# A change to a kernel

A Trainium2 kernel in Tile. Each change is traced through the code before it is run; then its result is given, and at the end why.

## The inputs

From the reference program:

~~~python
D_MODEL = 1024
BATCH = 1
SEQ = 2048
DEPTH = 1
GRID_W = 64
CTX_LEN = 256
D_MIX = D_MODEL
RET_HEADS = 4
RET_DK = 128
RET_DV = 128
RET_W = RET_HEADS * RET_DV
RET_CHUNK = 128
ATT_HEADS = 8
ATT_KV_HEADS = 2
ATT_DH = 64
ATT_W = ATT_HEADS * ATT_DH
ATT_BLOCK = 128
WINDOW = 128
ROPE_BASE = 10000.0
EPS = 1e-6
NEG = -1e30
SPLIT_SIZES = (RET_HEADS * RET_DK, RET_HEADS * RET_DK, RET_W, RET_W,
               ATT_W, ATT_KV_HEADS * ATT_DH, ATT_KV_HEADS * ATT_DH, ATT_W)
IN_COLS = 4 * RET_W + 2 * ATT_W + 2 * ATT_KV_HEADS * ATT_DH
kernel_name = "hymba_retention_swa_sink_prefix_dit"
_drawn_inputs = setup_inputs
def setup_inputs(seed: int = 0) -> dict:
    key = jax.random.key(seed)
    ks = jax.random.split(key, 12)
    f32 = jnp.float32
    x = jax.random.normal(ks[0], (BATCH, SEQ, D_MODEL), f32)
    c = jax.random.normal(ks[1], (BATCH, D_MODEL), f32)
    ctx = jax.random.normal(ks[2], (BATCH, CTX_LEN, D_MODEL), f32)
    c_ctx = jax.random.normal(ks[3], (D_MODEL,), f32)
    w_ada = jax.random.normal(ks[4], (DEPTH, D_MODEL, 3 * D_MODEL), f32) * (0.5 * D_MODEL ** -0.5)
    b_ada = jax.random.normal(ks[5], (DEPTH, 3 * D_MODEL), f32) * 0.02
    w_in = jax.random.normal(ks[6], (DEPTH, D_MODEL, IN_COLS), f32) * (D_MODEL ** -0.5)
    base_logit = jnp.log(2.0 ** (5.0 + jnp.arange(RET_HEADS, dtype=f32)) - 1.0)
    ret_decay_logit = base_logit[None, None, :] + 0.1 * jax.random.normal(ks[7], (DEPTH, 2, RET_HEADS), f32)
    ret_gn_w = 1.0 + 0.02 * jax.random.normal(ks[8], (DEPTH, RET_W), f32)
    att_sink = 0.5 * jax.random.normal(ks[9], (DEPTH, ATT_HEADS), f32)
    w_out = jax.random.normal(ks[10], (DEPTH, D_MIX, D_MODEL), f32) * (D_MIX ** -0.5)
    final_norm_w = 1.0 + 0.02 * jax.random.normal(ks[11], (D_MODEL,), f32)
    return {"x": x, "c": c, "ctx": ctx, "c_ctx": c_ctx, "w_ada": w_ada, "b_ada": b_ada,
            "w_in": w_in, "ret_decay_logit": ret_decay_logit, "ret_gn_w": ret_gn_w,
            "att_sink": att_sink, "w_out": w_out, "final_norm_w": final_norm_w}
def setup_inputs(seed=0):
    import zlib
    import numpy as np
    out = dict(_drawn_inputs(seed))
    spreads = {}
    factors = {'ctx': 3.282, 'b_ada': 3.832, 'ret_gn_w': 8.0, 'att_sink': 8.0, 'final_norm_w': 2.826}
    for name, (base, spread) in spreads.items():
        noise = np.random.default_rng([zlib.crc32(name.encode()), seed]).standard_normal(out[name].shape)
        drawn = base * np.exp(spread * noise) if base else spread * noise
        out[name] = __import__('jax').numpy.asarray(drawn.astype(out[name].dtype))
    for name, factor in factors.items():
        out[name] = (out[name] * factor).astype(out[name].dtype)
    return out
~~~

## The kernel

This version passes the check below. Parts that the changes do not touch are left out, as marked.

~~~python
from contextlib import ExitStack, nullcontext
import concourse.bass as bass
import concourse.tile as tile
from concourse import mybir
from concourse.masks import make_identity
from concourse._compat import with_exitstack
F32 = mybir.dt.float32
F32R = mybir.dt.float32r
BF16 = mybir.dt.bfloat16
AF = mybir.ActivationFunctionType
ALU = mybir.AluOpType
PSUM = bass.MemoryType.PSUM
DRAM = bass.MemoryType.DRAM
P = 128
D = 1024
NK = D // P
SEQ = 2048
NB = SEQ // P
CTX = 256
GT = 512
RH = 4
AH = 8
EPS = 1e-6
NEG = -1e30
STEPS = (
    "a0 o0 O T0 r0 o1 a1 N0 T1 r1 o2 V0 U a2 N1 T2 o3 Y V1 o4 a3 N2 T3 o5 V2 q o6 T4 N3 o7 V3 S f V4",
    "a0 o0 O T0 o1 a1 N0 T1 R F0 F1 V0 a2 N1 T2 B V1 o2 a3 N2 T3 o3 V2 o4 T4 r2 N3 o5 V3 o6 V4 o7",
)
FIRST = "T0 Y T1 V0 T2 V1 q T3 V2 T4 G V3 S V4"
# ... lines 30 to 32 left out
def tile_hymba(
# ... lines 34 to 41 left out
    win: bass.AP,
    wout: bass.AP,
    par: bass.AP,
    fnw: bass.AP,
    roper: bass.AP,
    ropea: bass.AP,
    tabs: bass.AP,
    out: bass.AP,
):
    nc = tc.nc
    act, dve, pool, pe = nc.scalar, nc.vector, nc.gpsimd, nc.tensor
    const = ctx.enter_context(tc.tile_pool(name="const", bufs=1))
    dram = ctx.enter_context(tc.tile_pool(name="scratch", bufs=1, space=DRAM))
    d_qkv = dram.tile([NB, P, 3, RH, P], F32, name="d_qkv")
    d_aq = dram.tile([NB, 4, 2, P, P], F32, name="d_aq")
    d_k = dram.tile([2, 2, 64, SEQ + CTX], F32, name="d_k")
    d_v = dram.tile([NB + 2, P, 2, P], F32, name="d_v")
    d_g = dram.tile([NB, P, 2, RH, P], F32, name="d_g")
    d_st = dram.tile([NB, P, 2, RH, P], F32, name="d_st")
    ident = const.tile([P, P], F32, name="ident")
    make_identity(nc, ident)
    ones = const.tile([P, P], F32, name="ones")
    dve.memset(ones, 1.0)
    pr = const.tile([P, 54], F32, name="pr")
    act.dma_start(pr, par)
    nbada = const.tile([P, 24], F32, name="nbada")
    dve.tensor_copy(nbada, pr[:, 24:48])
    dve.tensor_scalar(nbada[:, 8:16], nbada[:, 8:16], 1.0, None, op0=ALU.add)
    lg = const.tile([P, 8], F32, name="lg")
# ... lines 71 to 78 stand in the diff
    eps1 = const.tile([P, 1], F32, name="eps1")
    dve.memset(eps1, EPS)
    hp = ctx.enter_context(tc.tile_pool(name="hp", bufs=4))
    def half(name, shape, dt=F32R):
        return (hx if name[:2] in ("h2", "h0") else hp).tile(shape, dt, tag="half", name=name)
    def halves(name, shape):
        return [half(f"{name}{c}", shape) for c in "hl"]
    def rounded(dst, src, eng="pool"):
        if eng == "pool":
            pool.tensor_scalar(dst, src, 1.0, 0.0, op0=ALU.mult, op1=ALU.add)
        elif eng == "act":
            act.activation(dst, src, AF.Copy)
        else:
            dve.tensor_copy(dst, src)
    def inv_sqrt(dst, src, eps):
        pool.tensor_scalar(dst, src, EPSV[eps], 0.0, op0=ALU.add, op1=ALU.add)
        pool.tensor_tensor(dst, dst, half4[:, 0 : dst.shape[-1]], op=ALU.pow)
        return dst
    p1 = ExitStack()
    wp = p1.enter_context(tc.tile_pool(name="wp", bufs=2))
    hx = p1.enter_context(tc.tile_pool(name="hx", bufs=2))
    tp = p1.enter_context(tc.tile_pool(name="tp", bufs=6))
    pacc = p1.enter_context(tc.tile_pool(name="pacc", bufs=5, space=PSUM))
    pr1 = ExitStack()
    ptp = pr1.enter_context(tc.tile_pool(name="ptp", bufs=3, space=PSUM, side="right"))
    ld = pr1.enter_context(tc.tile_pool(name="ld", bufs=7, side="right"))
    def tmp(name, shape=(P, GT), dt=F32):
        return tp.tile(list(shape), dt, tag="t", name=name)
    rsm = p1.enter_context(tc.tile_pool(name="rsm", bufs=2))
    acc2 = const.tile([P, NK, 2, 2], F32, name="acc2")
    mod = const.tile([P, NK, 2, 2], F32, name="mod")
    def lnexp():
        tc.keep_in_program_order(act.preload_act_table_set("natural_log_exp_and_others"))
    def load_x(src, n, name):
        tiles = []
        per = min(NK, 1024 // n)
        for i in range(NK // per):
            t = ld.tile([P, per, n], F32, tag="ld", name=f"{name}_{i}")
# ... lines 117 to 119 left out
    PE = {}
    class Stats:
        def __init__(self, n, name):
            self.n, self.nt, self.name = n, n // P, name
        def by_column(self, x, room):
# ... lines 125 to 127 left out
            dve.tensor_tensor(room[0], room[0], room[1], op=ALU.add)
            dve.tensor_tensor(room[0][:, 0:2], room[0][:, 0:2], room[0][:, 2:4], op=ALU.add)
            dve.tensor_tensor(room[0][:, 0], room[0][:, 0], room[0][:, 1], op=ALU.add)
# ... lines 131 to 133 left out
        def by_row(self, pl, tag, b0):
            self.ss = rsm.tile([P, 4], F32, tag="ss", name=f"ss_{self.name}")[:, : self.nt]
            for t in range(self.nt):
                x = pl.tile([P, D], F32, tag=tag, name=f"xr_{self.name}_{t}")
                nc.sync.dma_start(x, xn[(b0 + t) * P : (b0 + t + 1) * P, :])
                act.activation(x, x, AF.Square, accum_out=self.ss[:, t : t + 1])
        def roots(self):
            r = self.r = rsm.tile([P, 2, 4], F32, tag="rs", name=f"r_{self.name}")
            act.activation(r[:, 1, : self.nt], self.ss, AF.Identity, bias=eps1, scale=1.0 / D)
            pool.tensor_tensor(r[:, 0, : self.nt], r[:, 1, : self.nt], half4[:, : self.nt], op=ALU.pow)
            self.dg = tmp(f"dg_{self.name}")[:, : self.n]
            for t in range(self.nt):
                dst, rt = self.dg[:, t * P : (t + 1) * P], r[:, 0, t : t + 1]
                PE["diag"] = act.activation(dst, ident, AF.Copy, scale=rt)
# ... lines 148 to 152 left out
    def silu_row(t, i):
        nc.sync.dma_start(t[0:1], crow[i : i + 1])
        for n in range(2):
            s = slice(n * GT, (n + 1) * GT)
# ... lines 157 to 160 left out
    def weigh(w, row, a):
        return dve.scalar_tensor_tensor(w, w, 1.0, row, op0=ALU.mult, op1=ALU.mult, accum_out=a)
    def behind(i):
        return tc.issue_after(i.ins) if i else nullcontext()
    def ada(pl, tag, row, kc, which, after=(None, None)):
        for j in range(2):
            w = pl.tile([P, D], F32, tag=tag, name=f"wss{which}_{kc}_{j}")
# ... lines 168 to 170 left out
        dve.tensor_tensor(mod[:, kc, which], acc2[:, kc, which], nbada[:, kc:16:8], op=ALU.add)
    def modulate(x, r, which, ht, k):
        shk, sck = mod[:, k, which, 0:1], mod[:, k, which, 1:2]
        PE["scaled"] = dve.scalar_tensor_tensor(x, x, sck, r, op0=ALU.mult, op1=ALU.mult)
        PE["high"] = act.activation(ht[0][:, k, :], x, AF.Identity, bias=shk)
        return dve.scalar_tensor_tensor(ht[1][:, k, :], x, shk, ht[0][:, k, :], op0=ALU.add, op1=ALU.subtract)
    H = {}
    def prep(g):
# ... lines 179 to 181 left out
        def rows():
            r = st.spread()
            H[g] = halves(f"h{g}", [P, NK, GT])
            for k in range(NK):
                modulate(xk[k], r, 0, H[g], k)
        return lambda: None, st.roots, rows
    def prep_ctx():
        xk = [ctx_x[:, k, :] for k in range(NK)]
        st = Stats(CTX, "xc")
        def begin():
            nc.sync.dma_start(ctx_x, ctxt)
            st.by_column(ctx_x, [ld.tile([P, 4, CTX], F32, tag="ld", name=f"sqc{i}") for i in range(2)])
            silu_row(row1, 1)
        def column(k):
            if k == 0:
                r = st.spread()
                for x in xk:
                    dve.tensor_tensor(x, x, r, op=ALU.mult)
            ada(ld, "ld", row1, k, 1)
            x = xk[k]
            act.activation(x, x, AF.Identity, bias=mod[:, k, 1, 0:1], scale=mod[:, k, 1, 1:2])
            rounded(hc[0][:, k, :], x, "act")
            dve.tensor_tensor(hc[1][:, k, :], x, hc[0][:, k, :], op=ALU.subtract)
        return [begin, lambda: (st.roots(), decays())] + [lambda k=k: column(k) for k in range(NK)]
    def decays():
        lnexp()
        t8 = tmp("t8", (P, 8))
        dve.scalar_tensor_tensor(t8, pr[:, 0:8], -1.0, pr[:, 0:8], op0=ALU.mult, op1=ALU.max)
        e8 = tmp("e8", (P, 8))
        act.activation(e8, t8, AF.Exp, scale=-1.0)
        u8 = tmp("u8", (P, 8))
        dve.tensor_scalar(u8, e8, 1.0, None, op0=ALU.add)
        d8 = tmp("d8", (P, 8))
        dve.tensor_scalar(d8, u8, 1.0, None, op0=ALU.subtract)
        dve.tensor_tensor(d8, e8, d8, op=ALU.subtract)
        q8 = tmp("q8", (P, 8))
        dve.reciprocal(q8, u8)
        dve.tensor_tensor(d8, d8, q8, op=ALU.mult)
        act.activation(u8, u8, AF.Ln)
# ... lines 221 to 228 stand in the diff
                act.activation(wdec[:, 2 * h + dr : 2 * h + dr + 1], pr[:, 48 + dr : 49 + dr], AF.Exp, scale=lc)
                for t in range(2):
                    o = 8 * t + 2 * h + dr
                    e = 50 + 2 * t + dr
                    act.activation(wctx[:, o : o + 1], pr[:, e : e + 1], AF.Exp, scale=lc)
        act.activation(gC, lg, AF.Exp, scale=float(P))
    def fine_rows(name):
        rows = [tmp(f"wr_{name}f{i}", (P, 2, 256)) for i in range(4)]
        for i in range(4):
            nc.sync.dma_start(rows[i], win[CHUNKS.index(name)][:, 2 * i : 2 * i + 2, :])
        return rows
    def load_w(name, uid, parts=(0, 1), w=None, fine=None, hi="pool"):
        ci = CHUNKS.index(name)
        if w is None:
            w = wp.tile([P, 2, NK, 256], F32R, tag="w", name=f"w_{uid}")
        for i in parts:
            if not fine:
                raw = ld.tile([P, 4, 256], F32, tag="ld", name=f"wr_{uid}_{i}")
                nc.sync.dma_start(raw, win[ci][:, 4 * i : 4 * i + 4, :])
            for j in range(2):
                ks = slice(4 * i + 2 * j, 4 * i + 2 * j + 2)
# ... lines 250 to 254 left out
                dve.tensor_tensor(w[:, 1, ks, :], r2, w[:, 0, ks, :], op=ALU.subtract)
        return w
    PASSES = ((0, 0), (0, 1), (1, 0))
    def cols_by_tok(w, c0, ht, n, name, side=False, at={}, pin=False):
        ps = (ptp if side else pacc).tile([P, GT], F32, tag="tp" if side else "acc", name=name)[:, :n]
        for k in range(NK):
            for f in at.get(k, ()):
                f()
            with tc.issue_after(PE["S"].ins) if pin else nullcontext():
                for i, (a, b) in enumerate(PASSES):
                    pe.matmul(
                        ps,
                        w[:, a, k, c0 : c0 + P],
# ... lines 268 to 272 left out
    def tok_by_cols(w, ht, t, name):
        ps = pacc.tile([P, GT], F32, tag="acc", name=name)[:, :256]
        for k in range(NK):
            for i, (a, b) in enumerate(PASSES):
# ... lines 277 to 284 left out
    def rope(p1_, p2_, tab, name):
        c, s = tab[:, 0, :], tab[:, 1, :]
        m = [tmp(f"m{i}_{name}") for i in range(4)]
        dve.tensor_tensor(m[0], p1_, c, op=ALU.mult)
        dve.tensor_tensor(m[1], p2_, s, op=ALU.mult)
        dve.tensor_tensor(m[2], p1_, s, op=ALU.mult)
        dve.tensor_tensor(m[3], p2_, c, op=ALU.mult)
        dve.tensor_tensor(m[0], m[0], m[1], op=ALU.subtract)
        dve.tensor_tensor(m[2], m[2], m[3], op=ALU.add)
        return m[0], m[2]
    def split(src, name, n=GT, np_=P):
        hi = tmp(f"hi_{name}", dt=F32R)[:np_, :n]
        lo = tmp(f"lo_{name}", dt=F32R)[:np_, :n]
        rounded(hi, src, "act")
        dve.tensor_tensor(lo, src, hi, op=ALU.subtract)
# ... lines 300 to 322 left out
    def background(n=1):
        for _ in range(min(n, len(spare))):
# ... lines 325 to 328 left out
    def do_rk(pair, g, ps, kind):
# ... lines 330 to 332 left out
        if kind == "rk":
            kn = kp.tile([P, 2, 4, 2, 2, 64], F32R, tag="kn", name=f"kn{pair}{g}", bufs=1)
            KN[(pair, g)] = kn
            later.append(lambda: key_rows(pair, g, y, kn))
    def key_rows(pair, g, y, kn):
            for bp in range(2):
                pt = ptp.tile([P, 2, 2, 2, 64], F32, tag="tp", name=f"pk{pair}{g}{bp}")
                for bb in range(2):
                    for half in range(2):
                        t0 = (2 * bp + bb) * P
                        pe.transpose(
                            pt[:, bb, half].rearrange("p h d -> p (h d)"), y[half][:, t0 : t0 + P], ident
                        )
                for bb in range(2):
                    hi, lo = (kn[:, i, 2 * bp + bb].rearrange("p h s d -> p s h d") for i in range(2))
                    act.activation(hi, pt[:, bb], AF.Copy)
                    dve.tensor_tensor(lo, pt[:, bb], hi, op=ALU.subtract)
    def weighted(src, wcol, pair, base, tag, name, fine):
        vw = [up.tile([P, 2, 2, P], F32R if fine else F32, tag=f"vw{i}", name=f"{name}{i}") for i in ((0, 1) if fine else (tag,))]
        for hh in range(2):
            x = src[:, hh * P : (hh + 1) * P]
            for dr in range(2):
                o = base + 2 * (2 * pair + hh) + dr
                w = wcol[:, o : o + 1]
                act.activation(vw[0][:, hh, dr, :], x, AF.Copy, scale=w)
# ... lines 358 to 399 left out
    def ctx_rk(pair, w):
        ck = kp.tile([P, 2, 2, 2, 64], F32, tag="ck", name=f"ck{pair}", bufs=1)
        for t in range(2):
            ps = tok_by_cols(w, hc, t, f"crk{pair}{t}")
            flush()
            act.activation(
                ck[:, t].rearrange("p h s d -> p s h d"), ps.rearrange("p (s h d) -> p s h d", s=2, h=2), AF.Copy
# ... lines 407 to 415 left out
    def ctx_states(pair, vws):
# ... lines 417 to 426 left out
        rb = up.tile([P, 2, P], F32, tag="rb", name=f"rb{pair}_i", bufs=3)
# ... lines 428 to 430 left out
    sfw = const.tile([P, RH, P], F32, name="sfw")
    def store_k(y, half, c0, n, name):
        for kv in range(2):
            for hl in range(2):
                nc.sync.dma_start(
                    d_k[kv, hl, 32 * half : 32 * half + 32, c0 : c0 + n],
                    y[hl][32 * kv : 32 * kv + 32, :].bitcast(F32),
                )
    def store_v(vt, n, b0, name):
        for t in range(n // P):
            pt = ptp.tile([P, GT], F32, tag="tp", name=f"pv{name}{t}")[:, :P]
            pe.transpose(pt, vt[:, t * P : (t + 1) * P], ident)
            vv = up.tile([P, 2, 2, 64], F32R, tag="vv", name=f"vv{name}{t}")
            src = pt.rearrange("p (v d) -> p v d", v=2)
            act.activation(vv[:, :, 0, :], src, AF.Copy)
            dve.tensor_tensor(vv[:, :, 1, :], src, vv[:, :, 0, :], op=ALU.subtract)
            nc.sync.dma_start(d_v[b0 + t], vv.rearrange("p v s d -> p v (s d)").bitcast(F32))
    def do_kv(g, w):
        pk = cols_by_tok(w, 0, H[g], GT, f"ak{g}")
# ... lines 450 to 452 left out
        m = [tmp(f"m{i}_{name}")[:64] for i in range(4)]
        dve.tensor_tensor(m[0], pk[0:64], tab[0:64, 0, :], op=ALU.mult)
        dve.tensor_tensor(m[1], pk[64:128], tab[64:128, 1, :], op=ALU.mult)
        dve.tensor_tensor(m[2], pk[0:64], tab[0:64, 1, :], op=ALU.mult)
        dve.tensor_tensor(m[3], pk[64:128], tab[64:128, 0, :], op=ALU.mult)
        dve.tensor_tensor(m[0], m[0], m[1], op=ALU.subtract)
        dve.tensor_tensor(m[2], m[2], m[3], op=ALU.add)
        for half in range(2):
            store_k(split(m[2 * half], f"{name}{half}", np_=64), half, g * GT, GT, name)
        pv = cols_by_tok(w, P, H[g], GT, f"av{g}")
        vt = tmp(f"vt{g}")
        act.activation(vt, pv, AF.Copy)
        later.append(lambda: store_v(vt, GT, 4 * g, f"x{g}"))
    def ctx_kv(w):
        pk = cols_by_tok(w, 0, hc, CTX, "cak")
        flush()
        for half in range(2):
            kt = tmp(f"ck{half}")[:64, :CTX]
            act.activation(kt, pk[64 * half : 64 * half + 64], AF.Copy)
            store_k(split(kt, f"ck{half}", n=CTX, np_=64), half, SEQ, CTX, "ck")
        pv = cols_by_tok(w, P, hc, CTX, "cav")
        vt = tmp("vtc")[:, :CTX]
        act.activation(vt, pv, AF.Copy)
        later.append(lambda: store_v(vt, CTX, NB, "c"))
    def do_aq(gq, g, ps):
        y = rope(ps[0], ps[1], rope_tab("a", g), f"aq{gq}{g}")
        for half in range(2):
            sp = split(y[half], f"aq{gq}{g}{half}")
            for hl in range(2):
                nc.sync.dma_start(
                    d_aq[4 * g : 4 * g + 4, 2 * hl + half, gq].rearrange("b p t -> p b t"),
                    sp[hl].rearrange("p (b t) -> p b t", b=4).bitcast(F32),
                )
    def do_gate(which, idx, g, ps, pin=False, t=None):
        t = tmp(f"g{which}{idx}{g}") if t is None else t
# ... lines 488 to 496 left out
    gcol = const.tile([P, NK], F32, name="gcol")
    def gate_columns():
        def begin():
            silu_row(row2, 0)
        def column(k):
            wg = ld.tile([P, D], F32, tag="ld", name=f"wgt{k}")
            nc.sync.dma_start(wg, wgt[k])
            weigh(wg, row2, gcol[:, k : k + 1])
            if k == NK - 1:
                dve.tensor_tensor(gcol, gcol, nbada[:, 16:24], op=ALU.add)
        return [begin] + [lambda k=k: column(k) for k in range(NK)]
    def gate_row():
        gbc = ld.tile([P, D], F32, tag="ld", name="gbc")
        for k in range(NK):
            dg = tmp(f"dg{k}")[:, :P]
            dve.tensor_scalar(dg, ident, gcol[:, k : k + 1], None, op0=ALU.mult)
# ... lines 513 to 516 left out
    def wout_rows(i):
        rows = []
        for k in range(4):
            kk = 4 * i + k
            f = ld.tile([P, D], F32, tag="ld", name=f"wf{kk}")
            nc.sync.dma_start(f, wout[kk])
            dve.scalar_tensor_tensor(
                f, f, pr[:, 16 + kk : 17 + kk], wbits["gbc"], op0=ALU.mult, op1=ALU.mult
            )
            rows.append(f)
        return rows
    def wout_split(i, rows):
        wt = halves(f"wg{i}", [P, 4, D])
        for k, f in enumerate(rows):
            for n in range(2):
                s = slice(n * GT, (n + 1) * GT)
                rounded(wt[0][:, k, s], f[:, s])
# ... lines 534 to 559 stand in the diff
            nc.sync.dma_start(QKV[b], d_qkv[b])
    def load_st(b):
        if b < NB:
            ST[b] = l2.tile([P, 2, RH, P], F32, tag="st", name=f"st{b}")
            nc.sync.dma_start(ST[b], d_st[b])
    def load_gr(b):
        if b >= NB:
            return
        GR[b] = l2.tile([P, RH, P], F32, tag="gr", name=f"gr{b}")
        nc.sync.dma_start(GR[b], d_g[b, :, 0])
    def load_first():
        e = wp.tile([P, 8, RH, P], F32, tag="w", name="first")
        QKV[0], ST[0], RT[0] = e[:, 0:3], e[:, 3:5], (e[:, 5:7], e[:, 7])
        nc.sync.dma_start(QKV[0], d_qkv[0])
        nc.sync.dma_start(ST[0], d_st[0])
# ... lines 575 to 585 stand in the diff
    def load_late(b):
        if b >= NB:
            return
        tiles_late(b)
        if b:
            nc.sync.dma_start(GA[b], d_g[b, :, 1])
        else:
# ... lines 593 to 623 stand in the diff
            m4[:, 1, j : j + 1], m4[:, 0, j : j + 1], -0.125, nsink[:, h : h + 1], op0=ALU.mult, op1=ALU.min
        )
        act.activation(
            pb[:, j, 0 : n + 1], pb[:, j, 0 : n + 1], AF.Exp, bias=m4[:, 1, j : j + 1], scale=0.125,
# ... lines 628 to 634 stand in the diff
            pb[:, j, 0:n], pb[:, j, 0:n], m4[:, 2, j : j + 1], 0.0, op0=ALU.mult, op1=ALU.add
        )
    BANKS = {"o": 1, "z": 2, "t": 3}
    def bank(name, tag="t", shape=(P, RH, P)):
        return (pwr if tag == "o" else pw).tile(list(shape), F32, tag=tag, name=name, bufs=BANKS[tag])
    def ret_queries(b):
        if b:
            RT[b] = (
                s1.tile([P, 2, RH, P], F32, tag="qd", name=f"qd{b}", bufs=1),
                s2.tile([P, RH, P], F32, tag="sd", name=f"sd{b}", bufs=1),
            )
        with behind(PE["norm"] if b > 1 else None):
            for dr in range(2):
                pool.tensor_tensor(RT[b][0][:, dr], QKV[b][:, 0], C2["decq"][:, dr], op=ALU.mult)
    def ret_scores(b):
        q, kT = QKV[b][:, 0], QKV[b][:, 1]
# ... lines 651 to 654 left out
        dve.tensor_tensor(sd, ps, C2["dmat"], op=ALU.mult)
    def ret_values(b):
        qd, sd = RT[b]
        rf, st, v = RF[b], ST[b], QKV[b][:, 2]
        py = bank(f"y{b}", "t" if b else "o")
# ... lines 660 to 663 left out
        act.activation(sd, py, AF.Copy)
    def ret_moments(b):
        qd, sd = RT[b]
        small = (lambda n, w: s2.tile([P, RH, w], F32, tag=n, name=f"{n}{b}")) if b else (lambda n, w: tmp(n, (P, RH, w)))
# ... lines 668 to 672 left out
    def ret_norm(b):
        _, sd, mv, ra = RT[b]
        ra = ra.rearrange("p h i -> p i h")
        rs = inv_sqrt(ra[:, 0], mv[:, :, 1], 1)
        dve.scalar_tensor_tensor(ra[:, 1], mv[:, :, 0], -1.0, rs, op0=ALU.mult, op1=ALU.mult)
        RT[b] = (RT[b][0], sd, rs, ra)
    def ret_rows(b, heads, behind=None):
        _, sd, rs, ra = RT[b]
        with tc.issue_after(behind.ins) if behind else nullcontext():
            for h in heads:
                act.activation(sd[:, h, :], sd[:, h, :], AF.Identity, bias=ra[:, 1, h : h + 1], scale=rs[:, h : h + 1])
    def ret_state(b):
        rf, st = RF[b], ST[b]
        nf = st[:, 0] if b else rf
        with behind(PE["low"] if b else None):
            for h in range(RH):
                dve.scalar_tensor_tensor(
                    nf[:, h], rf[:, h], gC[:, h : h + 1], st[:, 0, h], op0=ALU.mult, op1=ALU.add
                )
        RF[b + 1] = nf
    def tables():
        c2 = ctx.enter_context(tc.tile_pool(name="c2", bufs=2, side="right", reuse_waits="tile"))
        C2["pool"] = c2
# ... lines 696 to 702 stand in the diff
        for dup in range(2):
            nc.sync.dma_start(
# ... lines 705 to 736 stand in the diff
            {"rk": lambda: ctx_rk(idx, w), "rv": lambda: ctx_rv(idx, w), "kv": lambda: ctx_kv(w)}[kind]()
        elif kind == "rv":
            do_rv(idx, g, w)
        elif kind == "kv":
            do_kv(g, w)
        elif kind in ("rg", "ag"):
            for c in range(2):
                ps = cols_by_tok(w, c * P, H[g], GT, f"{name}{g}{c}")
                flush()
                do_gate(0 if kind == "rg" else 1, 2 * idx + c, g, ps)
        else:
            finish(name, g, [cols_by_tok(w, c * P, H[g], GT, f"{name}{g}{c}") for c in range(2)])
    def finish(name, g, ps):
        flush()
        if name[:2] == "aq":
            do_aq(int(name[-1]), g, ps)
        else:
            do_rk(int(name[-1]), g, ps, name[:2])
    rp = pr1.enter_context(tc.tile_pool(name="rp", bufs=2, side="right"))
    ps0 = ExitStack()
    st0 = ps0.enter_context(tc.tile_pool(name="st0", bufs=5, side="right"))
    row0 = st0.tile([P, D], F32, tag="row", name="row0", bufs=1)
# ... lines 759 to 766 left out
    def warm(n):
        pd = pacc.tile([P, GT], F32, tag="acc", name=f"warm{n}")
        for _ in range(n):
# ... lines 770 to 778 left out
    zero4 = rsm.tile([P, 4], F32, tag="zero", name="zero4", bufs=1)
# ... lines 780 to 785 left out
    def add(x, y):
        fixed(dve.tensor_tensor(x, x, y, op=ALU.add))
    sq = [tmp(f"sq_x3_{k}") if k < 4 else ld.tile([P, GT], F32, tag="ld", name=f"sq_x3_{k}") for k in range(NK)]
    def square(k):
        if k == 7:
            fixed(dve.tensor_tensor(sq[k], x3[:, k], x3[:, k], op=ALU.mult))
        else:
            fixed(act.activation(sq[k], x3[:, k], AF.Square))
    for i in range(2):
        square(2 * i)
        square(2 * i + 1)
        add(sq[2 * i], sq[2 * i + 1])
    add(sq[0], sq[2])
# ... lines 799 to 801 left out
    add(sq[4], sq[5])
# ... lines 803 to 806 left out
    add(sq[6], sq[7])
# ... lines 808 to 811 left out
    tick = rsm.tile([P, 1], F32, tag="tick", name="tick", bufs=1)
# ... lines 813 to 817 left out
    H[3] = halves("h3", [P, NK, GT])
# ... lines 819 to 827 left out
    def start_load(q):
        for pair in range(2):
            raw = ld.tile([P, 2, 2, 256], F32, tag="ld", name=f"wr_s{pair}_{q}")
            for i in range(2):
                n = CH[2 * pair + i]
                nc.sync.dma_start(raw[:, i], win[CHUNKS.index(n)][:, 2 * q : 2 * q + 2, :])
# ... lines 834 to 838 left out
    def start_low(q, chunks):
        for n in chunks:
            w, ks = startw[n], slice(2 * q, 2 * q + 2)
            dve.tensor_tensor(w[:, 1, ks, :], raws[n], w[:, 0, ks, :], op=ALU.subtract)
    for k in range(NK):
        ada(st0, "ada", row0, k, 0, (PE["scaled"],) * 2 if k else (None, ticked))
        if k % 2 == 0:
            start_load(k // 2)
            with behind(None if k else PE["diag"]):
# ... lines 848 to 850 left out
        modulate(x3[:, k], r3 if k else ps3, 0, H[3], k)
        if k == 0:
            r3 = rp.tile([P, GT], F32, tag="rope", name="r3")
            with behind(PE["high"]):
                start_high(0, CH[1:])
                act.activation(r3, ps3, AF.Copy)
            with behind(PE["scaled"]):
# ... lines 858 to 863 left out
        for n in CH if k < NK - 1 else ("rq1", "rg0", "rg1", "rq0"):
            for c in range(2):
                for i, (a, b) in enumerate(PASSES):
# ... lines 867 to 875 left out
    kp = pr1.enter_context(tc.tile_pool(name="kp", bufs=2, side="right", reuse_waits="tile"))
    up = pr1.enter_context(tc.tile_pool(name="up", bufs=2, side="right", reuse_waits="tile"))
    r2 = s2g.spread()
    ps = [cols_by_tok(wa, c * P, H[3], GT, f"aq03{c}") for c in range(2)]
    H[2] = halves("h2", [P, NK, GT])
    def rows2(a, b):
        for k in range(a, b):
            modulate(xk2[k], r2, 0, H[2], k)
# ... lines 884 to 890 left out
    for k in range(NK):
        for c, ps in enumerate(tiles):
            for i, (a, b) in enumerate(PASSES):
                pe.matmul(
                    ps, startw["rg0"][:, a, k, c * P : (c + 1) * P], H[2][b][:, k, :],
# ... lines 896 to 898 left out
    for c, ps in enumerate(tiles):
        do_gate(0, c, 2, ps)
    room = half("room", [P, 4, D], F32)
    hc = half("hc", [P, 2, NK, CTX])
    hc = [hc[:, 0], hc[:, 1]]
    ctx_x = room[:, 0:2, :].rearrange("p a (k t) -> p (a k) t", t=CTX)
# ... lines 905 to 919 left out
    def retention(i, gs, before=lambda name, g: None):
        w = weights(i), weights(i + 1, 0)
        for n, g in enumerate(gs):
# ... lines 923 to 931 left out
    for i, (name, half_) in enumerate(order[:3]):
# ... lines 933 to 938 left out
    def ahead(name, g):
        if (name, g) == ("rv1", 2):
            X.extend(prep(1))
    X = []
# ... lines 943 to 945 left out
    for g, x in zip(groups, X):
# ... lines 947 to 951 left out
    squares, roots, rows = prep(0)
# ... lines 953 to 956 left out
    rows()
    weights(10, 0)
    unit("ag1", 3, wb)
    for i, (name, half_) in enumerate(order[10:21], 10):
# ... lines 961 to 976 left out
    pS = ctx.enter_context(tc.tile_pool(name="pS", bufs=1, space=PSUM, side="right", reuse_waits="tile"))
    pwr = ctx.enter_context(tc.tile_pool(name="pwr", bufs=1, space=PSUM, side="right", reuse_waits="tile"))
# ... lines 979 to 988 left out
    jobs = {
        "s": lambda: (ret_queries(0), ret_scores(0)),
        "y": lambda: (ret_values(0), ret_moments(0), ret_norm(0), ret_rows(0, range(RH)), ret_state(0)),
    }
    for i in range(8):
        jobs[str(i)] = lambda i=i: head(i)
    ps = []
    for c, weave in enumerate(WEAVE):
        at = {int(w[0]): [jobs[x] for x in w[1:]] for w in weave.split()}
        ps.append(cols_by_tok(wb, c * P, H[0], GT, f"ag10{c}", at=at, pin=True))
    for i in range(2):
        dve.tensor_copy(C2["glast"][:, i], ps[i])
    flush()
    p1.close()
    l2 = ctx.enter_context(tc.tile_pool(name="l2", bufs=2, reuse_waits="tile"))
# ... lines 1004 to 1038 stand in the diff
        pool.tensor_tensor(MA[b][:, 1, ks, :], mf, MA[b][:, 0, ks, :], op=ALU.subtract)
    def ret_out(b):
        sd = RT[b][1]
        pt = bank(f"yt{b}")
        for h in range(RH):
            pe.transpose(pt[:, h], sd[:, h], ident)
        g = GR[b]
        dve.tensor_tensor(g, pt, g, op=ALU.mult)
        MR[b] = s1.tile([P, 2, RH, P], F32R, tag="mr", name=f"mr{b}")
        rounded(MR[b][:, 0], g, "pool" if b else "dve")
        (pool if b else dve).tensor_tensor(MR[b][:, 1], g, MR[b][:, 0], op=ALU.subtract)
    PZ = {}
    def proj(b, n2, k):
        if k == 0:
            PZ[n2] = bank(f"pz{b}_{n2}", "z", (P, GT))
        m = (MR if k < RH else MA)[b]
        s = slice(n2 * GT, (n2 + 1) * GT)
        for i, (a, c) in enumerate(PASSES):
# ... lines 1057 to 1060 left out
        if k == NK - 1:
            dve.tensor_tensor(XB[b][:, s], PZ[n2], XB[b][:, s], op=ALU.add)
# ... lines 1063 to 1068 left out
    def final_sum(b):
        ss = s2.tile([P, 1], F32, tag="ss", name=f"ss{b}")
        junk = s1.tile([P, D], F32, tag="junk", name=f"junk{b}", bufs=1)
        act.activation(junk, XB[b], AF.Square, scale=1.0 / 32, accum_out=ss)
        RZ[b] = inv_sqrt(s2.tile([P, 1], F32, tag="rz", name=f"rz{b}"), ss, 0)
    def final(b, n):
        x = XB[b][:, n * GT : (n + 1) * GT]
        dve.scalar_tensor_tensor(x, x, RZ[b], fw[:, n * GT : (n + 1) * GT], op0=ALU.mult, op1=ALU.mult)
        nc.sync.dma_start(out[b * P : (b + 1) * P, n * GT : (n + 1) * GT], x)
    def last(b):
        xb = XB[b]
        ss = s2.tile([P, 2], F32, tag="sl", name="sl")
        junk = s1.tile([P, D], F32, tag="junk", name="junkl", bufs=1)
        rz = s2.tile([P, 1], F32, tag="rz", name="rzl")
        hs = [slice(n * GT, (n + 1) * GT) for n in range(2)]
        for n in range(2):
            for i in range(4):
                proj(b, n, 4 + i)
            act.activation(junk[:, hs[n]], xb[:, hs[n]], AF.Square, scale=1.0 / 32, accum_out=ss[:, n : n + 1])
            if n == 0:
                pool.tensor_scalar(ss[:, 0:1], ss[:, 0:1], EPS, 0.0, op0=ALU.add, op1=ALU.add)
            dve.tensor_tensor(xb[:, hs[n]], xb[:, hs[n]], fw[:, hs[n]], op=ALU.mult)
        pool.tensor_tensor(rz, ss[:, 0:1], ss[:, 1:2], op=ALU.add)
        pool.tensor_tensor(rz, rz, half4[:, 0:1], op=ALU.pow)
        act.activation(xb[:, hs[0]], xb[:, hs[0]], AF.Copy, scale=rz)
        dve.tensor_scalar(xb[:, hs[1]], xb[:, hs[1]], rz, None, op0=ALU.mult)
        for n in range(2):
            (nc.sync if n else act).dma_start(out[b * P : (b + 1) * P, hs[n]], xb[:, hs[n]])
    def last_gate():
        tc.keep_in_program_order(act.preload_act_table_set("silu_and_others"))
        for i in range(2):
            do_gate(1, 2 + i, 0, C2["glast"][:, i], True, t=C2["glast"][:, i])
        lnexp()
        nc.sync.dma_start(GA[0][:, 2:4], d_g[0, :, 1, 2:4])
    load_gr(0)
    load_late(0)
    load_qkv(1)
    load_st(1)
    load_gr(1)
    load_att(1)
    for t in range(2 * NB):
        b, kv = t // 2, t % 2
        nb_, nkv = (t + 1) // 2, (t + 1) % 2
        if kv == 0:
            load_qkv(b + 2)
        else:
# ... lines 1115 to 1121 stand in the diff
            if b and more:
                ret_state(b)
                load_st(b + 1)
            load_gr(b + 2)
        ops = {
# ... lines 1127 to 1134 stand in the diff
            "R": lambda k: more and ret_values(b + 1),
            "B": lambda k: more and ret_moments(b + 1),
            "r": lambda k: ret_rows(b, (2 * k, 2 * k + 1), PE["phl"]) if k < 2 else more and ret_norm(b + 1),
            "Y": lambda k: ret_out(b),
            "U": state,
            "f": lambda k: final_sum(b - 1),
            "F": lambda n: b and final(b - 1, n),
            "G": lambda k: last_gate(),
        }
        for w in (STEPS[kv] if t else FIRST + " U").split():
            ops[w[0]](int(w[1:] or 0))
    att_out(NB - 1, 1)
    last(NB - 1)
def _tables(np):
    f = np.float32
    pos = np.arange(SEQ)
    rows, cols = (pos // 64).astype(f), (pos % 64).astype(f)
    def axial(half):
        nf = half // 2
        inv = np.power(f(10000.0), -np.arange(nf, dtype=f) / f(nf)).astype(f)
        ang = np.concatenate([rows[:, None] * inv, cols[:, None] * inv], axis=-1).astype(f)
        cs = np.stack([np.cos(ang).T, np.sin(ang).T], axis=1)
# ... lines 1157 to 1160 left out
    tabs = np.stack(
# ... lines 1162 to 1171 left out
    expo = np.stack([P - 1 - i, i, CTX - 1 - i, i, P - 1 - i, P + i], axis=1).astype(f)
    return axial(64), axial(32), tabs, expo
def _columns(np):
# ... lines 1175 to 1177 left out
        for pair in range(2):
            order.append([base + (2 * pair + h) * 128 + 64 * s + d for s in range(2) for h in range(2) for d in range(64)])
    rk0, rk1, rq0, rq1 = order
    aq = [
        [2048 + (4 * g + h) * 64 + 32 * s + d for s in range(2) for h in range(4) for d in range(32)] for g in range(2)
    ]
    kv = [2560 + 64 * h + 32 * s + d for s in range(2) for h in range(2) for d in range(32)] + list(range(2688, 2816))
    span = lambda b: list(range(b, b + 256))
    where = {
        "rk0": rk0, "rk1": rk1, "rq0": rq0, "rq1": rq1, "rv0": span(1024), "rv1": span(1280),
        "kv": kv, "aq0": aq[0], "aq1": aq[1], "rg0": span(1536), "rg1": span(1792), "ag0": span(2816), "ag1": span(3072),
    }
    return np.asarray([where[c] for c in CHUNKS])
def kernel(**inputs):
# ... lines 1192 to 1198 left out
    roper, ropea, tabs, expo = _tables(np)
    wa, ba = g["w_ada"][0], g["b_ada"][0]
    rep = lambda v: np.broadcast_to(v.reshape(1, -1), (P, v.size))
    by_k = lambda a: a.reshape(NK, P, *a.shape[1:]).swapaxes(0, 1)
    ss = wa[:, : 2 * D].reshape(D, 2, NK, P).transpose(2, 3, 1, 0)
    par = np.concatenate(
        [
            rep(g["ret_decay_logit"][0]),
            rep(g["att_sink"][0]),
            g["ret_gn_w"][0].reshape(RH, P).T,
            np.ones((P, 4), np.float32),
            ba.reshape(24, P).T,
# ... lines 1211 to 1214 left out
    lay = {
        "xt": x.reshape(4, GT, NK, P).transpose(0, 3, 2, 1),
        "xn": x,
        "ctxt": by_k(ctxx.T),
        "crow": np.stack([g["c"][0], g["c_ctx"]]),
        "wss": ss,
        "wgt": wa[:, 2 * D :].T.reshape(NK, P, D),
        "win": g["w_in"][0][:, _columns(np)].reshape(NK, P, len(CHUNKS), 256).transpose(2, 1, 0, 3),
        "wout": g["w_out"][0].reshape(NK, P, D),
        "par": par,
        "fnw": rep(g["final_norm_w"]),
        "roper": roper,
        "ropea": ropea,
        "tabs": tabs,
# ... lines 1229 to 1231 left out
    for name, a in lay.items():
        a = np.ascontiguousarray(a)
        arrays[f"in_{name}"] = a
        args.append(nc.dram_tensor(f"in_{name}", a.shape, _mybir.dt.from_np(a.dtype), kind="ExternalInput").ap())
    args.append(nc.dram_tensor("out_0", (SEQ, D), _mybir.dt.float32, kind="ExternalOutput").ap())
# ... lines 1237 to 1239 left out
    return np.asarray(r.results[0]["out_0"]).reshape(1, SEQ, D)
~~~

## The check

Each version is built for the chip and then run in the instruction-level simulator with its race detector on. The run must end, and the outputs must be finite and agree with the reference within bounds. A version can fail by a data race, a semaphore race, a deadlock, NaN or inf, wrong values, a read of memory that it has not written, or a refusal by the build. The simulator fills memory that was never written with NaN and refuses most reads of bytes that still belong to an earlier tile. Tile gives a tile its slot at its first write; tiles of one tag take their slots in the order in which the code first writes them, while other ready work may be reordered; a deadlock over slots is found when the kernel is built.

## Change 1, to the kernel above

~~~diff
--- before.py
+++ after.py
@@ -71,8 +71,8 @@
     wdec = const.tile([P, 16], F32, name="wdec")
     wctx = const.tile([P, 16], F32, name="wctx")
     gC = const.tile([P, 8], F32, name="gC")
-    nsink = const.tile([P, 8], F32, name="nsink")
-    sink8 = const.tile([P, 8], F32, name="sink8")
+    nsink = const.tile([P, 4], F32, name="nsink")
+    sink8 = const.tile([P, 4], F32, name="sink8")
     EPSV = (EPS, EPS * P)
     half4 = const.tile([P, 4], F32, name="half4")
     dve.memset(half4, -0.5)
@@ -221,8 +221,10 @@
         dve.tensor_tensor(u8, u8, d8, op=ALU.add)
         dve.tensor_scalar(t8, pr[:, 0:8], 0.0, None, op0=ALU.min)
         dve.tensor_tensor(lg, t8, u8, op=ALU.subtract)
-        dve.tensor_scalar(nsink, pr[:, 8:16], -1.0, None, op0=ALU.mult)
-        dve.tensor_scalar(sink8, pr[:, 8:16], 8.0, None, op0=ALU.mult)
+        for i in range(2):
+            rows = slice(64 * i, 64 * i + 64)
+            dve.tensor_scalar(nsink[rows], pr[rows, 8 + i : 16 : 2], -1.0, None, op0=ALU.mult)
+            dve.tensor_scalar(sink8[rows], pr[rows, 8 + i : 16 : 2], 8.0, None, op0=ALU.mult)
         for h in range(RH):
             for dr in range(2):
                 lc = lg[:, 4 * dr + h : 4 * dr + h + 1]
@@ -534,26 +536,43 @@
                 dve.tensor_tensor(wt[1][:, k, s], f[:, s], wt[0][:, k, s], op=ALU.subtract)
         WG.append(wt)
     C2 = {}
-    def window(b):
-        slots = sorted((x % 3, x) for x in (b - 1, b, b + 1) if 0 <= x < NB)
-        return slots, [x - b + 1 for _, x in slots]
-    MASKS = (0, 1, 2, 1, 1, 1, 2, 0, 1, 1, 1, 0, 1, 1)
-    def mask_at(b):
-        want = tuple(window(b)[1]) + (1, 1)
-        return next(i for i in range(len(MASKS)) if MASKS[i : i + len(want)] == want)
+    def window(b, sub):
+        w = [("F", 0, P), ("C", P, P), ("H", 2 * P, 64)] if sub == 0 else [("H", 64, 64), ("C", P, P), ("F", 2 * P, P)]
+        return w[(b == 0) : 3 - (b == NB - 1)]
+    def columns(b, sub):
+        at, n = {}, 0
+        for name, _, m in window(b, sub):
+            at[name] = (n, m)
+            n += m
+        return {**at, "X": (n, P), "Y": (n + P, P)}, n + CTX
+    WIN = 2 * P + 64
+    MASK0 = (0, WIN + CTX)
+    MASKL = (2 * (WIN + CTX), 2 * (WIN + CTX) + 2 * P + CTX)
+    def mask(b, sub):
+        n = columns(b, sub)[1]
+        o = MASKL[sub] if b == NB - 1 else MASK0[sub] + window(0, sub)[0][1] * (b == 0) - 64 * sub * (b == 0)
+        return C2["msk"][:, o : o + n]
     VW, QKV, ST, AQ, GR, GA, XB, MR, MA, PB, RF, RT = ({} for _ in range(12))
-    def load_kv(b):
-        if b >= NB:
-            return
+    def load_keys(s, b, n):
         for kv in range(2):
             for dup in range(2):
                 nc.sync.dma_start(
-                    C2["kwin"][64 * dup : 64 * dup + 64, kv, :, b % 3, :].bitcast(F32),
-                    d_k[kv, :, :, b * P : (b + 1) * P].rearrange("s d t -> d s t"),
+                    C2["kwin"][64 * dup : 64 * dup + 64, kv, :, s * P : (s + n) * P].bitcast(F32),
+                    d_k[kv, :, :, b * P : (b + n) * P].rearrange("s d t -> d s t"),
                 )
-        v = C2["pool"].tile([P, 2, P], F32R, tag="v", name=f"vwin{b}", bufs=4)
-        nc.sync.dma_start(v.bitcast(F32), d_v[b])
-        VW[b] = v
+    def load_kv(b):
+        w = (b - 1) % 3
+        if b < NB:
+            v = C2["pool"].tile([P, 2, P], F32R, tag="v", name=f"vwin{b}", bufs=4)
+            nc.sync.dma_start(v.bitcast(F32), d_v[b])
+            VW[b] = v
+        if w == 0 and b > 1 and b <= NB:
+            load_keys(0, b - 2, 2)
+        if b < NB:
+            load_keys(w + 2, b, 1)
+    def load_vs(b):
+        if b < NB:
+            nc.sync.dma_start(C2["vs"][0:64].bitcast(F32), d_v[b - 1, 64:P])
     def load_qkv(b):
         if b < NB:
             QKV[b] = l2.tile([P, 3, RH, P], F32, tag="qkv", name=f"qkv{b}")
@@ -575,11 +594,13 @@
     def load_att(b):
         if b >= NB:
             return
-        AQ[b] = C2["pool"].tile([P, AH, P], F32R, tag="aq", name=f"aq{b}")
-        for i in range(4):
-            nc.sync.dma_start(
-                AQ[b][32 * i : 32 * i + 32].bitcast(F32), d_aq[b, i].rearrange("g (j d) t -> d (g j) t", d=32)
-            )
+        AQ[b] = C2["pool"].tile([P, 2, AH, 64], F32R, tag="aq", name=f"aq{b}")
+        for sub in range(2):
+            for i in range(4):
+                nc.sync.dma_start(
+                    AQ[b][32 * i : 32 * i + 32, sub].bitcast(F32),
+                    d_aq[b, i, :, :, 64 * sub : 64 * sub + 64].rearrange("g (j d) t -> d (g j) t", d=32),
+                )
     def tiles_late(b):
         GA[b] = l2.tile([P, RH, P], F32, tag="ga", name=f"ga{b}")
         XB[b] = l2.tile([P, D], F32, tag="xb", name=f"xb{b}")
@@ -593,31 +614,29 @@
             nc.sync.dma_start(GA[b][:, 0:2], d_g[b, :, 1, 0:2])
         nc.sync.dma_start(XB[b], xn[b * P : (b + 1) * P, :])
     def att_head(b, kv, j):
-        slots = window(b)[0]
-        nl = len(slots) * P
+        sub, pair = j // 2, j % 2
+        win = window(b, sub)
+        nl = sum(m for _, _, m in win)
         n = nl + CTX
         o = 512 - nl
-        h = 4 * kv + j
-        ksel = {0: slice(0, 2), NB - 1: slice(0, 3, 2)}.get(b, slice(0, 3))
-        m0 = mask_at(b)
-        mk = C2["msk"][:, m0 : m0 + n // P].rearrange("p s t -> p (s t)")
+        c0 = b % 3 * P + win[0][1]
         if j == 0:
             PB[(b, kv)] = (
-                C2["pool"].tile([P, 4, 641], F32, tag="pb", name=f"p{b}_{kv}"),
+                C2["pool"].tile([P, 4, WIN + CTX + 1], F32, tag="pb", name=f"p{b}_{kv}"),
                 C2["pool"].tile([P, 3, 4], F32, tag="m4", name=f"m4{b}_{kv}"),
             )
-            pool.tensor_copy(PB[(b, kv)][0][:, :, n], sink8[:, 4 * kv : 4 * kv + 4])
         pb, m4 = PB[(b, kv)]
-        psc = pS.tile([P, 1024], F32, tag="S", name=f"S{b}_{h}")
+        if pair == 0:
+            pool.tensor_copy(pb[:, j : j + 2, n], sink8[:, 2 * kv : 2 * kv + 2])
+        h = 2 * kv + pair
+        q = AQ[b][:, sub, 2 * h : 2 * h + 2].rearrange("p h t -> p (h t)")
+        psc = pS.tile([P, 1024], F32, tag="S", name=f"S{b}_{kv}_{j}")
         for hl in range(2):
-            i = pe.matmul(
-                psc[:, o:512].rearrange("p (s t) -> p s t", t=P),
-                AQ[b][:, h, :], C2["kwin"][:, kv, hl, ksel], start=(hl == 0), stop=(hl == 1),
-            )
-            pe.matmul(psc[:, 512:768], AQ[b][:, h, :], C2["kctx"][:, kv, hl], start=(hl == 0), stop=(hl == 1))
+            i = pe.matmul(psc[:, o:512], q, C2["kwin"][:, kv, hl, c0 : c0 + nl], start=(hl == 0), stop=(hl == 1))
+            pe.matmul(psc[:, 512:768], q, C2["kctx"][:, kv, hl], start=(hl == 0), stop=(hl == 1))
         PE["S"] = i
         dve.tensor_tensor_reduce(
-            out=pb[:, j, 0:n], in0=psc[:, o : o + n], in1=mk, op0=ALU.add, op1=ALU.max,
+            out=pb[:, j, 0:n], in0=psc[:, o : o + n], in1=mask(b, sub), op0=ALU.add, op1=ALU.max,
             scale=1.0, scalar=-3e38, accum_out=m4[:, 0, j : j + 1],
         )
         dve.tensor_scalar(
@@ -628,7 +647,7 @@
             accum_out=m4[:, 2, j : j + 1],
         )
     def att_norm(b, kv, j):
-        n = len(window(b)[0]) * P + CTX
+        n = columns(b, j // 2)[1]
         pb, m4 = PB[(b, kv)]
         dve.reciprocal(m4[:, 2, j : j + 1], m4[:, 2, j : j + 1])
         PE["norm"] = pool.tensor_scalar(
@@ -696,7 +715,7 @@
         def new(n, shape, dt=F32):
             C2[n] = c2.tile(shape, dt, name=n, bufs=1)
             return C2[n]
-        new("kwin", [P, 2, 2, 3, P], F32R)
+        new("kwin", [P, 2, 2, 5 * P], F32R)
         load_kv(0)
         load_att(0)
         kctx = new("kctx", [P, 2, 2, CTX], F32R)
@@ -705,32 +724,35 @@
                 kctx[64 * dup : 64 * dup + 64].bitcast(F32),
                 d_k[:, :, :, SEQ : SEQ + CTX].rearrange("v s d t -> d v s t"),
             )
-        tb = [tmp(f"tb{i}").rearrange("p (i t) -> p i t", t=P) for i in range(2)]
-        for i in range(2):
-            n = min(4, 6 - 4 * i)
-            nc.sync.dma_start(tb[i][:, 0:n], tabs[:, 4 * i : 4 * i + n])
+        tb = tmp("tb0").rearrange("p (i t) -> p i t", t=P)
+        nc.sync.dma_start(tb, tabs[:, 0:4])
+        tri = tmp("tb1")[:, 0 : 3 * P]
+        parts = (("F", 0, 0, 4, 0, P), ("H", 0, 0, 5, P, 64), ("H", 1, 0, 4, P + 64, 64), ("F", 1, 64, 5, 2 * P, P))
+        for _, _, r, i, o, n in parts:
+            for dup in range(2):
+                nc.sync.dma_start(tri[64 * dup : 64 * dup + 64, o : o + n], tabs[r : r + 64, i, 0:n])
         load_kv(1)
         vctx = new("vctx", [P, 2, 2, P], F32R)
         for t in range(2):
             nc.sync.dma_start(vctx[:, t].bitcast(F32), d_v[NB + t])
-        fw = new("fw", [P, D])
-        nc.sync.dma_start(fw, fnw)
-        msk = new("msk", [P, 14, P], BF16)
+        msk = new("msk", [P, MASKL[1] + P + 64 + CTX], BF16)
         pool.memset(msk, 0.0)
-        for i, o in enumerate(MASKS):
-            if o != 1:
-                dve.tensor_copy(msk[:, i], tb[1][:, o // 2])
-        new("glast", [P, 2, GT])
+        for name, sub, _, _, o, n in parts:
+            for b, first_ in ((1, MASK0[sub]), (NB - 1, MASKL[sub])):
+                at = columns(b, sub)[0].get(name)
+                if at:
+                    dve.tensor_copy(msk[:, first_ + at[0] : first_ + at[0] + n], tri[:, o : o + n])
+        C2["glast"] = c2.tile([P, 2, GT], F32, tag="aq", name="glast")
         dmat = new("dmat", [P, RH, P])
         decq = new("decq", [P, 2, RH, P])
         t4 = tmp("td").rearrange("p (h t) -> p h t", t=P)
         for h in range(RH):
             t = t4[:, h]
-            dve.tensor_scalar(t, tb[0][:, 0], lg[:, h : h + 1], None, op0=ALU.mult)
-            dve.scalar_tensor_tensor(t, tb[0][:, 1], lg[:, 4 + h : 5 + h], t, op0=ALU.mult, op1=ALU.add)
+            dve.tensor_scalar(t, tb[:, 0], lg[:, h : h + 1], None, op0=ALU.mult)
+            dve.scalar_tensor_tensor(t, tb[:, 1], lg[:, 4 + h : 5 + h], t, op0=ALU.mult, op1=ALU.add)
             act.activation(dmat[:, h, :], t, AF.Exp)
             for dr in range(2):
-                act.activation(decq[:, dr, h, :], tb[0][:, 2 + dr], AF.Exp, scale=lg[:, 4 * dr + h : 4 * dr + h + 1])
+                act.activation(decq[:, dr, h, :], tb[:, 2 + dr], AF.Exp, scale=lg[:, 4 * dr + h : 4 * dr + h + 1])
     def unit(name, g, w):
         kind, idx = name[:2], int(name[-1]) if name[-1].isdigit() else 0
         if g == "c":
@@ -1004,35 +1026,57 @@
     s1 = ctx.enter_context(tc.tile_pool(name="s1", bufs=2, reuse_waits="tile"))
     s2 = ctx.enter_context(tc.tile_pool(name="s2", bufs=2, reuse_waits="tile"))
     pw = ctx.enter_context(tc.tile_pool(name="pw", bufs=1, space=PSUM, reuse_waits="tile"))
-    fw, vctx = C2["fw"], C2["vctx"]
+    vctx = C2["vctx"]
+    fw = s2.tile([P, D], F32, name="fw", bufs=1)
+    nc.sync.dma_start(fw, fnw)
+    for n, shape in (("vs", [P, 2, P]), ("phh", [P, 2, 4, P])):
+        C2[n] = s2.tile(shape, F32R, name=n, bufs=1)
+        pool.memset(C2[n].bitcast(F32), 0.0)
     PO, PH = {}, {}
+    TILES = "CFHXY"
+    def halves_of(b, kt):
+        return [sub for sub in range(2) if TILES[kt] in columns(b, sub)[0]]
     def att_t(b, kv, kt):
         pb = PB[(b, kv)][0]
         ppt = bank(f"pt{b}_{kv}_{kt}")
-        for j in range(4):
-            pe.transpose(ppt[:, j], pb[:, j, kt * P : (kt + 1) * P], ident)
-        phl = s2.tile([P, 2, 4, P], F32R, tag="phl", name=f"phl{b}_{kv}_{kt}", bufs=2)
-        PE["phl"] = act.activation(phl[:, 0], ppt, AF.Copy)
-        PE["low"] = dve.tensor_tensor(phl[:, 1], ppt, phl[:, 0], op=ALU.subtract)
+        subs = halves_of(b, kt)
+        for sub in subs:
+            c, m = columns(b, sub)[0][TILES[kt]]
+            for j in (2 * sub, 2 * sub + 1):
+                pe.transpose(ppt[:m, j], pb[:, j, c : c + m], ident)
+        phl = C2["phh"] if m < P else s2.tile([P, 2, 4, P], F32R, tag="phl", name=f"phl{b}_{kv}_{kt}", bufs=2)
+        js = slice(2 * subs[0], 2 * subs[-1] + 2)
+        PE["phl"] = act.activation(phl[:m, 0, js], ppt[:m, js], AF.Copy)
+        PE["low"] = dve.tensor_tensor(phl[:m, 1, js], ppt[:m, js], phl[:m, 0, js], op=ALU.subtract)
         PH[kt] = phl
     def att_v(b, kv, kt):
-        slots = window(b)[0]
-        nkt = len(slots) + 2
         if kt == 0:
             PO[kv] = bank(f"o{b}_{kv}", "o")
-        vt = VW[slots[kt][1]][:, kv, :] if kt < len(slots) else vctx[:, kt - len(slots), kv, :]
-        for hl in range(2):
-            pe.matmul(
-                PO[kv], vt, PH[kt][:, hl], start=(kt == 0 and hl == 0), stop=(kt == nkt - 1 and hl == 1)
-            )
+        t = TILES[kt]
+        if t in "CXY":
+            vt = VW[b][:, kv, :] if t == "C" else vctx[:, "XY".index(t), kv, :]
+            uses = [(vt, slice(0, 4))]
+        else:
+            near = {("F", 0): lambda: VW[b - 1], ("F", 1): lambda: VW[b + 1], ("H", 0): lambda: VW[b + 1],
+                    ("H", 1): lambda: C2["vs"]}
+            uses = [(near[(t, sub)]()[:, kv, :], slice(2 * sub, 2 * sub + 2)) for sub in halves_of(b, kt)]
+        for vt, js in uses:
+            for hl in range(2):
+                pe.matmul(
+                    PO[kv][:, js], vt, PH[kt][:, hl, js], start=(kt == 0 and hl == 0), stop=(kt == 4 and hl == 1)
+                )
     def att_out(b, kv):
         if kv == 0:
             MA[b] = s2.tile([P, 2, RH, P], F32R, tag="ma", name=f"ma{b}")
         ob = s2.tile([64, 4, P], F32, tag="ob", name=f"ob{b}_{kv}", bufs=1)
         act.activation(ob, PO[kv][64:128], AF.Copy)
+        po, o2 = (x.rearrange("p (s a) (h t) -> p s a h t", s=2, h=2) for x in (PO[kv], ob))
         mf = s2.tile([P, 2, P], F32, tag="mf", name=f"mf{b}_{kv}")
         for q in range(2):
-            dve.tensor_tensor(mf[64 * q : 64 * q + 64], PO[kv][0:64, q::2, :], ob[:, q::2, :], op=ALU.add)
+            dve.tensor_tensor(
+                mf[64 * q : 64 * q + 64].rearrange("p a (s t) -> p s a t", s=2), po[0:64, :, :, q], o2[:, :, :, q],
+                op=ALU.add,
+            )
         ks = slice(2 * kv, 2 * kv + 2)
         dve.tensor_tensor(mf, mf, GA[b][:, ks], op=ALU.mult)
         rounded(MA[b][:, 0, ks, :], mf)
@@ -1115,7 +1159,7 @@
             load_kv(b + 2)
             load_att(b + 2)
             load_late(b + 1)
-        nkt = len(window(b)[0]) + 2
+            load_vs(b + 1)
         more = b + 1 < NB
         nxt = nb_ < NB and t > 0
         def state(k):
@@ -1127,8 +1171,8 @@
             "a": lambda j: nxt and att_head(nb_, nkv, j),
             "N": lambda j: nxt and att_norm(nb_, nkv, j),
             "o": lambda i: piece(b - 1 + kv, kv, i),
-            "T": lambda k: k < nkt and att_t(b, kv, k),
-            "V": lambda k: k < nkt and att_v(b, kv, k),
+            "T": lambda k: att_t(b, kv, k),
+            "V": lambda k: att_v(b, kv, k),
             "O": lambda k: att_out((t - 1) // 2, 1 - kv),
             "S": lambda k: more and ret_scores(b + 1),
             "q": lambda k: more and ret_queries(b + 1),
~~~

### Trace

1. Hunks in order.
 - `nsink`, `sink8` shrink to `[P, 4]` and are filled per 64-partition half with columns `8 + i : 16 : 2`.
 - `window`, `mask`, `load_kv` are rewritten for 64-query halves; `columns`, `load_keys`, `load_vs` are new.
 - `load_att` lays `AQ` out as `[P, 2, AH, 64]`.
 - `att_head` indexes half, pair, `c0` and `mask(b, sub)`; `att_norm` takes a new `n`.
 - `tables`: `kwin` has 5 slots, `tb`/`tri` are reloaded, `msk` is flat, `glast` uses tag `aq`, and `fw` leaves c2.
 - Phase two: `fw`, `vs`, `phh` in `s2`; `att_t`, `att_v`, `att_out` work on tiles "CFHXY".
 - Main loop: `load_vs(b + 1)` is added in the odd branch and the `k < nkt` guards go.

2. Sinks. Partitions 0-63 get heads 0, 2, 4, 6 and 64-127 get heads 1, 3, 5, 7. In `att_head`, `h = 2 * kv + pair` and `q = AQ[b][:, sub, 2 * h : 2 * h + 2]` put head 2h on output rows 0-63 and 2h+1 on rows 64-127. Column h of `nsink` then holds the same two heads, and `sink8[:, 2 * kv : 2 * kv + 2]` fills j and j+1. The indices agree. The stationary operand is 64+64 contiguous columns, 128 in all.

3. Mask sizes. `WIN` = 320 and `WIN + CTX` = 576. `MASK0` = (0, 576), `MASKL` = (1152, 1664), and the width is 1664+128+64+256 = 2112. For b=0, sub 0: o = 128, n = 64+128+256 = 448, end 576. For b=0, sub 1: o = 576+128-64 = 640 if `window(0, 1)[0][1]` is P, n = 512, end 1152. For b=15: 1152+512 = 1664 and 1664+448 = 2112. Every read fits, and `pool.memset(msk, 0.0)` covers the tile.

4. PSUM scores. `o = 512 - nl` with nl at most 320 keeps the window part in the first bank; 512:768 lies in the second. Moving widths are 320 and 256, below 512.

5. Key slots, as `att_head` reads them: `c0 = b % 3 * P + win[0][1]`. With C at offset P, block b must be in slot b%3+1, b-1 in slot b%3, b+1 in slot b%3+2. For b=0, sub 0, `window` drops F and leaves C at P and H at 2P, so c0 = 128 and nl = 192: the read is columns 128:320, all of slot 1 and half of slot 2. Sub 1 reads 128:384.

6. Key slots, as `load_kv` writes them, with `w = (b - 1) % 3`:
 - load_kv(0): Python gives (-1)%3 = 2. The `w == 0` branch is skipped; `load_keys(w + 2, b, 1)` writes slot 4, columns 512:640.
 - load_kv(1): w = 0, but `b > 1` is false; slot 2 gets block 1.
 - load_kv(2), at t=1: w = 1, slot 3.
 - load_kv(3), at t=3: w = 2, slot 4.
 - load_kv(4), at t=5: w = 0, `load_keys(0, 2, 2)` writes slots 0-1, then slot 2.
 
7. Does anything else write slot 1 before the b=0 heads? `tables` prints `load_kv(0)`, `load_kv(1)` and no memset of `kwin`. The heads of block 0 are issued by `jobs[str(i)] = lambda i=i: head(i)`, in the weaves, before the main loop. No printed line writes columns 128:256 until t=5. The matmul `pe.matmul(psc[:, o:512], q, C2["kwin"][:, kv, hl, c0 : c0 + nl], ...)` for b=0 thus reads bytes of `kwin` that have not been written. Block 1 would read them too, its `c0` for sub 0 being 128. This does not depend on the schedule.

8. Later blocks. b=2 has blocks 1, 2, 3 in slots 2, 3, 4. b=3 has 2, 3, 4 in slots 0, 1, 2. The head calls of block 2, kv 1 are issued at t=4, before the overwrite at t=5, so the rotation is right from b=2 on. Only the start is off.

9. `vs`. Half 1's H tile needs `d_v[b-1, 64:P]`. At t=1, `load_vs(1)` loads the tail of block 0. At t=2, `V2` for (1, 0) reads it: right. At t=3, `load_vs(2)` stands in the odd branch, before the step list, so `vs` takes block 1's tail; then `V2` for (1, 1) reads it where block 0's is needed. That is a second fault, finite and wrong, for kv 1 of every block from 1 on. It comes after step 7 in time.

10. Is anything refused or deadlocked at build? Tag `aq` has two slots: aq0, glast, aq1, aq2. aq1 takes aq0's slot, whose readers are the block-0 heads in the weave; aq2 takes glast's, last read by `last_gate` at t=0, while `load_att(2)` comes at t=1. There is no cycle. `vwin` with 4 slots holds b-1 to b+2.

11. Space. `kwin` grows 4096 B, `msk` 640 B; `pb` falls 2 × 1024 B; `fw` and `glast` leave c2 with 8192 B. `s2` gains 4096+4096+1024 B. The net is about 3.7 KiB in phase two; the other pools are not all printed, so the total cannot be formed.

12. `att_t`: `ppt[:m, j]` has m = 64 or 128, starting at partition 0. `phh` rows 64-127 stay zero from the Pool memset in SBUF, as do those of `vs`, so 128-row matmuls add nothing there. `att_v` starts on kt 0 (C, all four j), one first flag over the bank; the later parts add where the written bits are set. The Trainium skill's PSUM page says such a flag clears the whole bank's bits for the quadrants written, and no second one follows in the group.

13. `att_out`: `(s a) (h t)` matches j = 2·sub+pair and the head parity; q selects the parity and destination half. PSUM gives one input and `ob` in SBUF the other, which is legal for VectorE.

14. Weighing: the space total stays open, but nothing printed points to a refusal. The slot-1 read in block 0 is certain on every schedule and comes before the wrong `vs` contents, which first matter at t=3. The forecast is a read of `kwin` bytes never written, with wrong values from `vs` behind it.

Verdict before the run: it reads memory that it has not written, or goes out of bounds (chance of passing: 3 in 100).

### Result

The version read memory that it had not written, or went out of bounds.

~~~text
RuntimeError: Attempt to read data for sbuf tensor kwin_6007 (id: 633) accessed memory that's potentially conflicting with
  - vw1_01_5074 (line 353, id: 524)
~~~

## Trying a fix

Step 7 found it: block 0's heads read kwin_6007 columns from 128, still vw1_01_5074's old bytes (line 353, `weighted`), because step 6 sends block 0 to slot 4. The repair must supply block 0 in slot 1. Step 9's `vs` overwrite also needs moving, to each block's even step.

~~~diff
--- before.py
+++ after.py
@@ -570,7 +570,7 @@
             load_keys(0, b - 2, 2)
         if b < NB:
-            load_keys(w + 2, b, 1)
+            load_keys(w + 2 if b else 1, b, 1)
     def load_vs(b):
-        if b < NB:
+        if 0 < b < NB:
             nc.sync.dma_start(C2["vs"][0:64].bitcast(F32), d_v[b - 1, 64:P])
     def load_qkv(b):
@@ -1156,9 +1156,9 @@
         if kv == 0:
             load_qkv(b + 2)
+            load_vs(b)
         else:
             load_kv(b + 2)
             load_att(b + 2)
             load_late(b + 1)
-            load_vs(b + 1)
         more = b + 1 < NB
         nxt = nb_ < NB and t > 0
~~~

Blocks 0 and 1 now find block 0 in slot 1, and later rotations stay as they were. `vs` is loaded at t=2b, after the last matmul of block b-1 that reads it and before `V2` of both kv halves of b; the guard keeps index -1 out. No tile grows. The new wait of the sync queue on earlier matmuls closes no cycle. Faults in left-out lines or in the half-block masks could still surface, but their printed arithmetic agrees. Chance of passing: 85 in 100.

The patched version passed the check.

The pass confirms that block 0 in slot 1 ends the unwritten read and that the build accepts the moved `vs` load; both faults are cured by the code's order, though the patched version was not run on a chip. No run tested the `vs` hunks alone. With one `vs` buffer, the load has less lead before `V2` of (b, 0): it now stands in that step, where it stood one step earlier. Nothing else of the change is given up.

## Why change 1 failed

The deciding rule lies in the code and in the checker, which refuses most reads of bytes that still belong to an earlier tile, a matmul's among them: each slot that a head reads must first have been written, with the block that the read offset expects there. The two formulas need not be the same; they have to agree on the slot of every block. Before the change `b % 3` placed each block's keys, and `ksel` selected only slots of loaded blocks. A chip would be harmed: queries of blocks 0 and 1 would be scored against leftover bytes instead of block 0's keys, by the code's own arithmetic (not run).

The trace in hindsight. The forecast was right. Steps 5 to 7 decided it. Step 7 rests partly on left-out lines for `head` and `WEAVE`, and the message names no instruction as the reader.

Step 9 found a real fault by the printed order, but is false in "kv 1 of every block from 1 on": `load_vs(16)` does nothing, so block 15 keeps the right tail, and the blocks concerned are 1 to 14. The patched version loads `vs` in the even step, before both kv halves of its block. The failing version stopped at the first fault.

Step 11 is false in "about 3.7 KiB": 4096+640-2048-8192+9216 is 3712 B, 3.6 KiB. It is also loose on `glast`, which stays in `c2` and only gives up its own 4096 B by sharing the slots of tag `aq`; the byte count is unchanged. The pass closes the open space total.

To carry over. When a rotating window gains a special layout, run the write slot and the read offset for block 0 as well as a middle block, minding Python's `(-1) % 3` = 2. For a single buffer refilled per block, also compare the refill with both kv passes that read it.
